# A change to a kernel

A Trainium2 kernel in Tile. Each change is traced through the code before it is run; then its result is given, and at the end why.

## The inputs

From the reference program:

~~~python
D_MODEL = 1024
BATCH = 1
SEQ = 1024
DEPTH = 2
DEC_BATCH = 8
DEC_SEQ = 1
PAST_LEN = 8192
PAGE_SIZE = 128
N_EVEN = (DEPTH + 1) // 2
N_ODD = DEPTH // 2
HGRN_WIDTH = D_MODEL // 2
HGRN_EXPAND = 128
HGRN_HEADS = HGRN_WIDTH // HGRN_EXPAND
HGRN_DK = HGRN_EXPAND
HGRN_DV = HGRN_WIDTH // HGRN_HEADS
HGRN_CHUNK = 64
CONF_WIDTH = D_MODEL - HGRN_WIDTH
CONF_KERNEL = 31
SC_WIDTH = D_MODEL
SC_KERNEL = 3
D_FF = 256 * math.ceil(8 * D_MODEL / 3 / 256)
EVEN_IN = 4 * HGRN_WIDTH + 2 * CONF_WIDTH
ALPHA = (2 * DEPTH) ** 0.25
BETA = (8 * DEPTH) ** -0.25
LN_EPS = 1e-5
RMS_EPS = 1e-6
kernel_name = "hgrn2_conformer_shortconv_hybrid_step"
_drawn_inputs = setup_inputs
def setup_inputs(seed: int = 0) -> dict:
    key = jax.random.key(seed)
    ks = jax.random.split(key, 32)
    nrm = lambda k, shp, s: jax.random.normal(k, shp, jnp.float32) * s
    d = D_MODEL
    even_col_scale = jnp.concatenate([
        jnp.ones((2 * HGRN_WIDTH,)), jnp.full((HGRN_WIDTH,), BETA), jnp.ones((HGRN_WIDTH,)),
        jnp.full((CONF_WIDTH,), BETA), jnp.ones((CONF_WIDTH,))]).astype(jnp.float32)
    sc_col_scale = jnp.concatenate([jnp.ones((2 * SC_WIDTH,)), jnp.full((SC_WIDTH,), BETA)]).astype(jnp.float32)
    return {
        "x_prompt": nrm(ks[0], (BATCH, SEQ, d), 1.0),
        "x_sample": nrm(ks[1], (DEC_BATCH, DEC_SEQ, d), 1.0),
        "state_hgrn": nrm(ks[2], (N_EVEN, DEC_BATCH, HGRN_HEADS, HGRN_DK, HGRN_DV), 0.3),
        "state_conf": nrm(ks[3], (N_EVEN, DEC_BATCH, CONF_KERNEL - 1, CONF_WIDTH), 0.5),
        "state_sconv": nrm(ks[4], (N_ODD, DEC_BATCH, SC_KERNEL - 1, SC_WIDTH), 0.5),
        "w_in_even": nrm(ks[5], (N_EVEN, d, EVEN_IN), d ** -0.5) * even_col_scale,
        "w_out_even": nrm(ks[6], (N_EVEN, HGRN_WIDTH + CONF_WIDTH, d), (HGRN_WIDTH + CONF_WIDTH) ** -0.5 * BETA),
        "hgrn_lb_logits": nrm(ks[7], (N_EVEN, HGRN_WIDTH), 0.1),
        "hgrn_gnorm_w": 1.0 + nrm(ks[8], (N_EVEN, HGRN_DV), 0.05),
        "conf_dw_w": nrm(ks[9], (N_EVEN, CONF_KERNEL, CONF_WIDTH), CONF_KERNEL ** -0.5),
        "conf_dw_b": nrm(ks[10], (N_EVEN, CONF_WIDTH), 0.02),
        "conf_ln_w": 1.0 + nrm(ks[11], (N_EVEN, CONF_WIDTH), 0.05),
        "conf_ln_b": nrm(ks[12], (N_EVEN, CONF_WIDTH), 0.02),
        "sc_w_in": nrm(ks[13], (N_ODD, d, 3 * SC_WIDTH), d ** -0.5) * sc_col_scale,
        "sc_conv_w": nrm(ks[14], (N_ODD, SC_KERNEL, SC_WIDTH), SC_KERNEL ** -0.5),
        "sc_w_out": nrm(ks[15], (N_ODD, SC_WIDTH, d), SC_WIDTH ** -0.5 * BETA),
        "ffn_w1": nrm(ks[16], (DEPTH, d, D_FF), d ** -0.5),
        "ffn_w3": nrm(ks[17], (DEPTH, d, D_FF), d ** -0.5 * BETA),
        "ffn_w2": nrm(ks[18], (DEPTH, D_FF, d), D_FF ** -0.5 * BETA),
        "ln_mix_w": 1.0 + nrm(ks[19], (DEPTH, d), 0.05),
        "ln_mix_b": nrm(ks[20], (DEPTH, d), 0.02),
        "ln_ffn_w": 1.0 + nrm(ks[21], (DEPTH, d), 0.05),
        "ln_ffn_b": nrm(ks[22], (DEPTH, d), 0.02),
    }
def setup_inputs(seed=0):
    import zlib
    import numpy as np
    out = dict(_drawn_inputs(seed))
    spreads = {}
    factors = {'hgrn_gnorm_w': 4.875, 'conf_dw_b': 3.933, 'conf_ln_w': 4.021, 'conf_ln_b': 8.0}
    for name, (base, spread) in spreads.items():
        noise = np.random.default_rng([zlib.crc32(name.encode()), seed]).standard_normal(out[name].shape)
        drawn = base * np.exp(spread * noise) if base else spread * noise
        out[name] = __import__('jax').numpy.asarray(drawn.astype(out[name].dtype))
    for name, factor in factors.items():
        out[name] = (out[name] * factor).astype(out[name].dtype)
    return out
~~~

## The kernel

This version passes the check below.

~~~python
from contextlib import ExitStack
import numpy as np
import concourse.bass as bass
import concourse.tile as tile
from concourse import mybir
from concourse._compat import with_exitstack
F32 = mybir.dt.float32
F32R = mybir.dt.float32r
U8 = mybir.dt.uint8
AF = mybir.ActivationFunctionType
ALU = mybir.AluOpType
PSUM = bass.MemoryType.PSUM
P = 128
D = 1024
SEQ = 1024
NS = 8
T = SEQ + NS
CH = ((0, 384), (384, 768), (768, 1032))
NK = D // P
DFF = 2816
NF = DFF // P
ALPHA = 4.0 ** 0.25
LN_EPS = 1e-5
RMS_EPS = 1e-6
DK = 128
KW = 31
O_BUFS = 8
W_BUFS = 3
SM_BUFS = 3
H_BUFS = 16
SL_BUFS = 6
R_BUFS = 4
WARM = 16
NFIRST = 3
M1 = 2
HD_BUFS = 12
HB_BUFS = 18
HC_BUFS = 24
TP_BUFS = 4
LATER = 1500
DVE_AFFINE = (0,)
DVE_AFFINE_LAST = (5, 6, 7)
SCRIPT = ("S00 C00 X1 C20 S10 C10 S20 G20 C30 S30 X2 C0b S0b G00 G30 G10 L0 Y0 S1b C1b P0 N0 S2b U U U "
          "U C2b S3b D C3b U U U U G01 D G21 G3b G11 L1 G02 G12 G22 R1 L2 Y1 P1 Y2 R2 N1 P2 N2")
NEARLY = 4 * SCRIPT.count("D")
LEVELS = (1, 2, 4, 8, 16, 32, 64)
V_LNMW, V_LNMB, V_LNFW, V_LNFB = 0, 16, 32, 48
V_DWB, V_CLW, V_CLB, V_GN, V_LB, V_SC, V_DW = 64, 68, 72, 76, 77, 81, 105
NV = V_DW + KW * 4
@with_exitstack
def trunk(ctx: ExitStack, tc: tile.TileContext, xT, win0, wout0, win1, wout1, w1, w3, w2, vecs, sh, scf, ssc,
          masks, eye, yT, hp, cp_o, sp_o, hs, cs_o, ss_o):
    nc = tc.nc
    VE, SC, GP, PE = nc.vector, nc.scalar, nc.gpsimd, nc.tensor
    const = ctx.enter_context(tc.tile_pool(name="const", bufs=1))
    big = ctx.enter_context(tc.tile_pool(name="big", bufs=1))
    lnp = ctx.enter_context(tc.tile_pool(name="lnp", bufs=2))
    wsp = ctx.enter_context(tc.tile_pool(name="wsp", bufs=W_BUFS))
    mmp = ctx.enter_context(tc.tile_pool(name="mmp", bufs=8 - SM_BUFS, space=PSUM))
    smp = ctx.enter_context(tc.tile_pool(name="smp", bufs=SM_BUFS, space=PSUM))
    r0, r2 = (big.tile([P, NK, CH[c][1] - CH[c][0]], F32, name=f"r{c}") for c in (0, 2))
    rc = [r0, None, r2]
    ut = r2.rearrange("p k t -> p (k t)")
    hid = []
    X = [[big.tile([P, 4, 384], F32R, name=f"x{c}{n}") for n in ("ha", "hb", "la", "lb")] for c in (0, 1)]
    x2h = big.tile([P, NK, CH[2][1] - CH[2][0]], F32R, name="x2h")
    x2l = big.tile([P, NK, CH[2][1] - CH[2][0]], F32R, name="x2l")
    def xp(k, c):
        if c == 2:
            return x2h[:, k, :], x2l[:, k, :]
        return X[c][k // 4][:, k % 4, :], X[c][2 + k // 4][:, k % 4, :]
    def load_r(c):
        a, b = CH[c]
        if c == 1:
            rc[1] = big.tile([P, NK, 384], F32, name="r1")
        nc.sync.dma_start(rc[c], xT[:, NK * a:NK * b].rearrange("p (k t) -> p k t", k=NK))
    def load_x(c, n):
        a, b = CH[c]
        src = xT[:, NK * a:NK * b].rearrange("p (k t) -> p k t", k=NK)
        for k in range(0, NK, n):
            if c == 0:
                raw = rc[0][:, k:k + n]
            else:
                raw = wsp.tile([P, NK * P], F32, name="raw", bufs=R_BUFS)
                raw = raw[:, :n * (b - a)].rearrange("p (k t) -> p k t", k=n)
            nc.sync.dma_start(raw, src[:, k:k + n, :])
            for j in range(n):
                split(*xp(k + j, c), raw[:, j])
            yield
    def split(hi, lo, src):
        SC.copy(hi, src)
        VE.tensor_tensor(lo, src, hi.bitcast(F32), ALU.subtract)
    wpools = [wsp]
    def unit_tiles():
        pool = wpools.pop(0)
        wpools.append(pool)
        raw = pool.tile([P, NK * P], F32, name="raw", bufs=R_BUFS if pool is wsp else W_BUFS)
        return raw.rearrange("p (k f) -> p k f", f=P), *(pool.tile([P, NK, P], F32R, name=n, bufs=W_BUFS) for n in ("wh", "wl"))
    def load_unit(src, kt, n=NK):
        raw, wh, wl = unit_tiles()
        src = src.rearrange("p (k f) -> p k f", f=P)
        for k in range(0, kt, n):
            e = min(k + n, kt)
            nc.sync.dma_start(raw[:, k:e], src[:, k:e])
            split(wh[:, k:e], wl[:, k:e], raw[:, k:e])
        return wh, wl, kt
    def mm(unit, c, parts=None):
        wh, wl, kt = unit
        ps = mmp.tile([P, 512], F32, name="mm")[:, :CH[c][1] - CH[c][0]]
        for k in range(kt):
            h, l = (parts or xp)(k, c)
            PE.matmul(ps, wl[:, k, :], h, start=k == 0, stop=False)
            PE.matmul(ps, wh[:, k, :], l, start=False, stop=False)
            PE.matmul(ps, wh[:, k, :], h, start=False, stop=k == kt - 1)
        return ps
    on1k = const.tile([P, P], F32, name="on1k")
    VE.memset(on1k, 1.0 / D)
    warm = smp.tile([P, 512], F32, name="sm")
    for _ in range(WARM):
        PE.matmul(warm[:, :P], on1k, on1k, start=True, stop=True)
    first_x = load_x(0, 2)
    next(first_x)
    first_unit = [load_unit(win0[4], NK, 4)]
    for _ in first_x:
        pass
    vec = const.tile([P, NV], F32, name="vec")
    nc.gpsimd.dma_start(vec, vecs)
    ident = const.tile([P, P], F32, name="ident")
    nc.gpsimd.dma_start(ident, eye)
    layer0 = ctx.enter_context(ExitStack())
    own = layer0.enter_context(tc.tile_pool(name="own", bufs=1))
    mk = own.tile([P, 7, 192], U8, name="mk")
    mkd = own.tile([P, 384], U8, name="mkd")
    mraw = big.tile([P, 8, 64], F32, name="mraw", tag="r1")
    nc.gpsimd.dma_start(mraw, masks)
    on512 = own.tile([P, P], F32, name="on512")
    VE.memset(on512, 1.0 / 512)
    ones = const.tile([P, 1], F32, name="ones")
    VE.memset(ones, 1.0)
    mhalf = const.tile([P, 8], F32, name="mhalf")
    VE.memset(mhalf, -0.5)
    GP.tensor_copy(mk.rearrange("p l (c i) -> p l c i", i=64),
                   mraw[:, 0:7, :].unsqueeze(2).broadcast_to([P, 7, 3, 64]))
    GP.tensor_copy(mkd.rearrange("p (c i) -> p c i", i=P), ident.unsqueeze(1).broadcast_to([P, 3, P]))
    lbl = vec[:, V_LB:V_LB + 4]
    lb = const.tile([P, 4], F32, name="lb")
    oml = const.tile([P, 4], F32, name="oml")
    lbt = const.tile([P, 4], F32, name="lbt")
    VE.tensor_tensor(lb, lbl, lbl, ALU.subtract)
    SC.activation(lbt, lb, AF.Exp)
    VE.reciprocal(lb, lbt)
    VE.tensor_tensor(lbt, lb, lbt, ALU.mult)
    VE.tensor_tensor(lb, lbt, lbt, ALU.subtract)
    VE.tensor_scalar(oml, lb, -1.0, 1.0, ALU.mult, ALU.add)
    def col(i):
        return vec[:, i:i + 1]
    def rsqrt_small(dst, src, scale, eps, n, p=P):
        VE.tensor_scalar(dst, src, scale, eps, ALU.mult, ALU.add)
        GP.tensor_tensor(dst, dst, mhalf[:p, :n], ALU.pow)
    steps = []
    def tick():
        if steps and next(steps[0], steps) is steps:
            steps.pop(0)
    def finish():
        while steps:
            tick()
    def begin(g):
        steps.append(g)
        if len(steps) == 1:
            tick()
    def normalise(pairs, w, onesm, denom, last=False):
        acc = lnp.tile([P, 2, 384], F32, name="acc")
        mu = smp.tile([P, 512], F32, name="sm")[:, :w]
        n = len(pairs) - last
        VE.tensor_tensor(acc[:, :, :w], pairs[0], pairs[1], ALU.add)
        for v2 in pairs[2:n]:
            VE.tensor_tensor(acc[:, :, :w], acc[:, :, :w], v2, ALU.add)
        VE.tensor_tensor(acc[:, 0, :w], acc[:, 0, :w], acc[:, 1, :w], ALU.add)
        PE.matmul(mu, onesm, acc[:, 0, :w], start=True, stop=not last)
        if last:
            VE.tensor_tensor(acc[:, 1, :w], pairs[-1][:, 0], pairs[-1][:, 1], ALU.add)
            PE.matmul(mu, onesm, acc[:, 1, :w], start=False, stop=True)
        yield
        nb = 4 if w == 384 else 3
        bw = w // nb
        st = smp.tile([P, 512], F32, name="sm")
        rs = lnp.tile([P, 4], F32, name="rs")
        acc2 = lnp.tile([P, 2, 384], F32, name="acc")
        for j, v2 in enumerate(pairs):
            VE.tensor_tensor(v2, v2, mu.unsqueeze(1).broadcast_to([P, 2, w]), ALU.subtract)
            if j == 0:
                sq = acc2
            elif last and j == 2:
                sq = lnp.tile([P, 2, 384], F32, name="acc")
            else:
                sq = lnp.tile([P, 2, 384], F32, name="sq", bufs=1)
            SC.square(sq[:, :, :w], v2)
            if j and not last:
                VE.tensor_tensor(acc2[:, :, :w], acc2[:, :, :w], sq[:, :, :w], ALU.add)
            if last or j == len(pairs) - 1:
                z = sq if last else acc2
                VE.tensor_tensor(z[:, 0, :w], z[:, 0, :w], z[:, 1, :w], ALU.add)
                for i in range(nb):
                    k = 4 * i + j if last else i
                    PE.matmul(st[:bw, k:k + 1], z[:, 0, i * bw:(i + 1) * bw], ones, start=True, stop=True)
        var = st[:bw, :nb]
        if last:
            var = rs[:bw, :nb]
            VE.tensor_reduce(var, st[:bw, :4 * nb].rearrange("p (i j) -> p i j", j=4), mybir.AxisListType.X, ALU.add)
        rsqrt_small(rs[:bw, :nb], var, 1.0 / denom, LN_EPS, nb, bw)
        yield
        pb = smp.tile([P, 512], F32, name="sm")[:, :w]
        for i in range(nb):
            PE.matmul(pb[:, i * bw:(i + 1) * bw], rs[:bw, i:i + 1].broadcast_to([bw, P]), ident[:bw, :bw],
                      start=True, stop=True)
        for j, v2 in enumerate(pairs):
            VE.tensor_tensor(v2, v2, pb.unsqueeze(1).broadcast_to([P, 2, w]), ALU.mult)
            if j % 2:
                yield
    def layer_norm(c, wi, bi, out=None):
        a, b = CH[c]
        view = rc[c]
        last = out is not None and c == 2
        yield from normalise([view[:, j:j + 2, :] for j in range(0, NK, 2)], b - a, on1k, D, last)
        for k in range(NK):
            v = view[:, k, :]
            if k in (DVE_AFFINE_LAST if last else DVE_AFFINE):
                VE.tensor_scalar(v, v, col(wi + k), col(bi + k), ALU.mult, ALU.add)
            else:
                SC.activation(v, v, AF.Identity, bias=col(bi + k), scale=col(wi + k))
            if out is None:
                split(*xp(k, c), v)
            elif k % 2:
                nc.sync.dma_start(out[:, NK * a:NK * b].rearrange("p (k t) -> p k t", k=NK)[:, k - 1:k + 1, :],
                                  view[:, k - 1:k + 1, :])
            if k % 2:
                yield
    def residual(m, c, ps, first):
        v = rc[c][:, m, :]
        if first:
            VE.scalar_tensor_tensor(v, v, ALPHA, ps, ALU.mult, ALU.add)
        else:
            VE.tensor_tensor(v, v, ps, ALU.add)
    def out_proj(wsrc, chunks):
        for m in range(NK):
            u = load_unit(wsrc[m], NK)
            for c in chunks:
                residual(m, c, mm(u, c), True)
            tick()
    def ffn_up(tile_of, l, m, chunks, put, table=True):
        sl = {}
        u = load_unit(w1[l, m], NK)
        for c in chunks:
            s = tile_of(CH[c][1] - CH[c][0])
            ps = mm(u, c)
            if table:
                SC.activation(s, ps, AF.Silu)
            else:
                SC.activation(s, ps, AF.Sigmoid)
                VE.tensor_tensor(s, ps, s, ALU.mult)
            sl[c] = s
        tick()
        u = load_unit(w3[l, m], NK)
        for c in chunks:
            s = sl[c]
            VE.tensor_tensor(s, mm(u, c), s, ALU.mult)
            split(*put(m, c), s)
        tick()
    def ffn_down(l, ms, chunks, get, first):
        n = len(ms)
        for m in range(NK):
            u = load_unit(w2[l, m][:, ms[0] * P:(ms[0] + n) * P], n)
            for c in chunks:
                ps = mm(u, c, lambda k, c: get(ms[k], c))
                residual(m, c, ps, c in first)
    with tc.tile_pool(name="hg", bufs=1) as hg, tc.tile_pool(name="hg2", bufs=2) as hg2:
        S_end = hg.tile([P, 4, P], F32, name="S_end")
        sc_bufs = [hg.tile([P, 384], F32, name=f"sc{i}") for i in range(2)]
        for t in sc_bufs:
            VE.memset(t, 0.0)
        uhist = hg.tile([P, 4, 30], F32, name="uhist")
        ctile = {}
        uts_used = {1: [], 2: []}
        otile = {}
        def hgrn(h, g, f, q, k, v):
            nch = 2 if g == 2 else 3
            W = nch * P
            sc_buf = sc_bufs[h % 2]
            fp, qp, kp = f[:, :W], q[:, :W], k[:, :W]
            ps = smp.tile([P, 512], F32, name="sm")
            for c in range(nch):
                s = slice(c * P, (c + 1) * P)
                PE.matmul(ps[:, s], kp[:, s], qp[:, s], start=True, stop=True)
            VE.copy_predicated(sc_buf[:, :W], mkd[:, :W], ps[:, :W])
            VE.tensor_tensor(qp, qp, fp, ALU.mult)
            tots = hg.tile([P, 384], F32, name="tots")
            tot, off = fp, 0
            for li, hh in enumerate(LEVELS):
                nb = W // (2 * hh)
                ps = smp.tile([P, 512], F32, name="sm")
                sr = P - hh if hh >= 8 else P
                for c in range(nch):
                    qr = qp[:, c * P:(c + 1) * P].rearrange("p (b two i) -> p b two i", two=2, i=hh)[:, :, 1, :]
                    PE.matmul(ps[:sr, c * 64:(c + 1) * 64].rearrange("p (b i) -> p b i", i=hh),
                              kp[:, c * P:c * P + sr], qr, start=True, stop=True)
                if hh == 64:
                    SC.copy(sc_buf[0:64, :W].rearrange("p (c t) -> p c t", c=nch)[:, :, 64:P],
                            ps[0:64, :W // 2].rearrange("p (c t) -> p c t", c=nch))
                else:
                    dst = sc_buf[:sr, :W].rearrange("p (b two i) -> p b two i", two=2, i=hh)[:, :, 1, :]
                    VE.copy_predicated(dst, mk[:sr, li, :W // 2].rearrange("p (b i) -> p b i", i=hh),
                                       ps[:sr, :W // 2].rearrange("p (b i) -> p b i", i=hh))
                t2 = tot.rearrange("p (b two) -> p b two", two=2)
                q4 = qp.rearrange("p (b two i) -> p b two i", two=2, i=hh)[:, :, 1, :]
                k4 = kp.rearrange("p (b two i) -> p b two i", two=2, i=hh)[:, :, 0, :]
                VE.tensor_tensor(q4, q4, t2[:, :, 0:1].broadcast_to([P, nb, hh]), ALU.mult)
                VE.tensor_tensor(k4, k4, t2[:, :, 1:2].broadcast_to([P, nb, hh]), ALU.mult)
                ntot = tots[:, off:off + nb]
                VE.tensor_tensor(ntot, t2[:, :, 0], t2[:, :, 1], ALU.mult)
                tot, off = ntot, off + nb
            Vt = hg.tile([P, 3, P], F32, name="Vt", bufs=2)
            Kt = hg.tile([P, 3, P], F32, name="Kt", bufs=2)
            for src, dst in ((v, Vt), (kp, Kt)):
                ps = smp.tile([P, 512], F32, name="sm")
                for c in range(nch):
                    PE.transpose(ps[:, c * P:(c + 1) * P], src[:, c * P:(c + 1) * P], ident)
                SC.copy(dst[:, :nch, :], ps[:, :W].rearrange("p (c k) -> p c k", k=P))
            Ss = hg.tile([P, 3, P], F32, name="Ss", bufs=2)
            ps = smp.tile([P, 512], F32, name="sm")
            for c in range(nch):
                PE.matmul(ps[:, c * P:(c + 1) * P], Kt[:, c, :], Vt[:, c, :], start=True, stop=True)
            S_prev = S_end[:, h, :]
            prev = None if g == 0 else S_prev
            for c in range(nch):
                u = ps[:, c * P:(c + 1) * P]
                dst = Ss[:, c, :]
                if prev is None:
                    SC.copy(dst, u)
                else:
                    VE.scalar_tensor_tensor(dst, prev, tot[:, c:c + 1], u, ALU.mult, ALU.add)
                prev = dst
            o = hg.tile([P, 384], F32, name="o", bufs=O_BUFS)
            rs = hg2.tile([P, 6], F32, name="hrs")
            po = smp.tile([P, 512], F32, name="sm")
            for c in range(nch):
                s = slice(c * P, (c + 1) * P)
                S0 = Ss[:, c - 1, :] if c else (None if g == 0 else S_prev)
                PE.matmul(po[:, s], sc_buf[:, s], Vt[:, c, :], start=True, stop=S0 is None)
                if S0 is not None:
                    PE.matmul(po[:, s], qp[:, s], S0, start=False, stop=True)
                osq = hg2.tile([P, P], F32, name="osq")
                SC.activation(osq, po[:, s], AF.Square, accum_out=rs[:, c:c + 1])
            SC.copy(o[:, :W], po[:, :W])
            rsqrt_small(rs[:, :nch], rs[:, :nch], 1.0 / P, RMS_EPS, nch)
            for c in range(nch):
                s = slice(c * P, (c + 1) * P)
                SC.activation(o[:, s], o[:, s], AF.Copy, scale=rs[:, c:c + 1])
            SC.copy(S_prev, Ss[:, nch - 1, :])
            if g == 2:
                nc.sync.dma_start(hp[h], S_prev)
                fs, qs, ks, vs = (z[:, W:W + NS] for z in (f, q, k, v))
                ps = smp.tile([P, 512], F32, name="sm")
                PE.transpose(ps[:NS, 0:P], vs, ident)
                PE.transpose(ps[:NS, P:2 * P], ks, ident)
                kv = hg.tile([NS, 2, P], F32, name="kv")
                SC.copy(kv, ps[:NS, 0:2 * P].rearrange("p (a k) -> p a k", k=P))
                po = smp.tile([P, 512], F32, name="sm")
                osm = o[:, W:W + NS]
                for b0 in range(0, NS, 4):
                    bs = slice(b0, b0 + 4)
                    vm = hg.tile([NS, 4, P], F32, name="vm")
                    S0t = hg.tile([P, 4, P], F32, name="S0t")
                    nc.sync.dma_start(S0t, sh[h][:, bs])
                    VE.tensor_tensor(vm, kv[:, 0:1, :].broadcast_to([NS, 4, P]),
                                     ident[:NS, bs].unsqueeze(2).broadcast_to([NS, 4, P]), ALU.mult)
                    for b in range(4):
                        SC.activation(S0t[:, b], S0t[:, b], AF.Copy, scale=fs[:, b0 + b:b0 + b + 1])
                    ps = smp.tile([P, 512], F32, name="sm")
                    pv = ps.rearrange("p (b v) -> p b v", v=P)
                    PE.matmul(pv, kv[:, 1, :], vm, start=True, stop=True)
                    VE.tensor_tensor(S0t, S0t, pv, ALU.add)
                    nc.sync.dma_start(hs[h][:, bs], S0t)
                    for b in range(4):
                        PE.matmul(po[:, b0 + b:b0 + b + 1], S0t[:, b, :], qs[:, b0 + b:b0 + b + 1], start=True, stop=True)
                SC.copy(osm, po[:, :NS])
                ssq = hg.tile([P, NS], F32, name="ssq")
                SC.square(ssq, po[:, :NS])
                st = smp.tile([P, 512], F32, name="sm")
                PE.matmul(st[:NS, 8:9], ssq, ones, start=True, stop=True)
                rsqrt_small(rs[:NS, 5:6], st[:NS, 8:9], 1.0 / P, RMS_EPS, 1, NS)
                PE.matmul(st[:, 16:16 + NS], rs[:NS, 5:6].broadcast_to([NS, P]), ident[:NS, :NS], start=True, stop=True)
                VE.tensor_tensor(osm, osm, st[:, 16:16 + NS], ALU.mult)
            otile[h, g] = o
        def head_units(h, gs):
            tiles = {g: [hg2.tile([P, 384], F32, name=n) for n in ("f", "q", "k", "v")] for g in gs}
            u = first_unit.pop() if first_unit else load_unit(win0[4 + h], NK)
            for g in gs:
                w = CH[g][1] - CH[g][0]
                f, k = tiles[g][0][:, :w], tiles[g][2][:, :w]
                ps = mm(u, g)
                SC.activation(f, ps, AF.Sigmoid)
                SC.activation(k, ps, AF.Sigmoid, scale=-1.0)
                SC.activation(f, f, AF.Identity, bias=lb[:, h:h + 1], scale=oml[:, h:h + 1])
                SC.activation(k, k, AF.Copy, scale=oml[:, h:h + 1])
            u = load_unit(win0[h], NK)
            for g in gs:
                q = tiles[g][1][:, :CH[g][1] - CH[g][0]]
                ps = mm(u, g)
                SC.activation(q, ps, AF.Sigmoid)
                VE.scalar_tensor_tensor(q, ps, DK ** -0.5, q, ALU.mult, ALU.mult)
            u = load_unit(win0[8 + h], NK)
            for g in gs:
                SC.copy(tiles[g][3][:, :CH[g][1] - CH[g][0]], mm(u, g))
            return tiles
        def put_y(k, c, y):
            split(*xp(k, c), y)
        def gate_units(h, gs):
            u = load_unit(win0[12 + h], NK)
            for g in gs:
                w = CH[g][1] - CH[g][0]
                ps = mm(u, g)
                gt = hg2.tile([P, 384], F32, name="ct")[:, :w]
                SC.activation(gt, ps, AF.Sigmoid)
                VE.scalar_tensor_tensor(gt, ps, col(V_GN), gt, ALU.mult, ALU.mult)
                o = otile[h, g]
                W = 256 if g == 2 else 384
                pt = smp.tile([P, 512], F32, name="sm")
                for c in range(0, W, P):
                    PE.transpose(pt[:, c:c + P], o[:, c:c + P], ident)
                VE.tensor_tensor(o[:, :W], pt[:, :W], gt[:, :W], ALU.mult)
                if g == 2:
                    VE.tensor_tensor(o[:, W:w], o[:, W:w], gt[:, W:w], ALU.mult)
        def conv(i, gs, u, acc):
            w = sum(CH[g][1] - CH[g][0] for g in gs)
            W = w - NS if 2 in gs else w
            VE.tensor_scalar(acc[:, :w], u[:, 30:30 + w], col(V_DW + 30 * 4 + i), col(V_DWB + i), ALU.mult, ALU.add)
            for d in range(1, KW):
                lo = d if gs[0] == 0 else 0
                VE.scalar_tensor_tensor(acc[:, lo:W], u[:, 30 + lo - d:30 + W - d], col(V_DW + (30 - d) * 4 + i),
                                        acc[:, lo:W], ALU.mult, ALU.add)
            if 2 in gs:
                st = hg.tile([P, NS, 30], F32, name="stc", tag="vm")
                nc.sync.dma_start(st, scf[i])
                nw = hg.tile([P, NS, 30], F32, name="ncs", tag="S0t")
                SC.copy(nw[:, :, 0:29], st[:, :, 1:30])
                SC.copy(nw[:, :, 29], u[:, 30 + W:30 + W + NS])
                nc.sync.dma_start(cs_o[i], nw)
                nc.sync.dma_start(cp_o[i], u[:, W:W + 30])
                dw = vec[:, V_DW:V_DW + 120].rearrange("p (j i) -> p i j", i=4)[:, i, :]
                VE.tensor_tensor(st, st, dw.unsqueeze(1).broadcast_to([P, NS, 30]), ALU.mult)
                ts = hg.tile([P, NS], F32, name="tcs")
                VE.tensor_reduce(ts, st, mybir.AxisListType.X, ALU.add)
                VE.tensor_tensor(acc[:, W:W + NS], acc[:, W:W + NS], ts, ALU.add)
        def conv_units(i, gs):
            off, w = {}, 0
            for g in gs:
                off[g] = 30 + w
                w += CH[g][1] - CH[g][0]
            if (gs, i // 2) not in ctile:
                t = hg.tile([P, 2, w], F32, name=f"cc{len(gs)}", bufs=2)
                ctile[gs, i // 2] = t
                for g in gs:
                    ctile[g, i // 2] = t[:, :, off[g] - 30:off[g] - 30 + CH[g][1] - CH[g][0]]
            n = 2112 // (30 + w)
            j = (30 + w) * (len(uts_used[len(gs)]) % n)
            uts_used[len(gs)].append(j)
            u_t = ut[:, j:j + 30 + w]
            parts = {g: u_t[:, off[g]:off[g] + CH[g][1] - CH[g][0]] for g in gs}
            u = load_unit(win0[20 + i], NK)
            for g in gs:
                SC.activation(parts[g], mm(u, g), AF.Sigmoid)
            u = load_unit(win0[16 + i], NK)
            for g in gs:
                VE.tensor_tensor(parts[g], mm(u, g), parts[g], ALU.mult)
            if gs[0]:
                SC.copy(u_t[:, 0:30], uhist[:, i, :])
            else:
                SC.copy(uhist[:, i, :], u_t[:, 384:414])
            p = tc.cur_priority
            tc.cur_priority = p + LATER
            conv(i, gs, u_t, ctile[gs, i // 2][:, i % 2, :])
            tc.cur_priority = p
        def conv_finish(g):
            w = CH[g][1] - CH[g][0]
            pairs = [ctile[g, j] for j in range(2)]
            yield from normalise(pairs, w, on512, 512)
            for i in range(4):
                v = pairs[i // 2][:, i % 2, :]
                sg = hg2.tile([P, 384], F32, name="ct")[:, :w]
                SC.activation(sg, v, AF.Sigmoid, bias=col(V_CLB + i), scale=col(V_CLW + i))
                SC.activation(v, v, AF.Identity, bias=col(V_CLB + i), scale=col(V_CLW + i))
                VE.tensor_tensor(v, v, sg, ALU.mult)
                put_y(4 + i, g, v)
                if i % 2:
                    yield
        def part(m, c):
            j = m % 4
            if not hid:
                hid.append(big.tile([P, 8, 384], F32R, name="hid", tag="r1"))
            return hid[0][:, j, :], hid[0][:, 4 + j, :]
        def rest_of_x(c):
            for _ in load_x(c, 2):
                pass
        def ct_tile(w):
            return hg2.tile([P, 384], F32, name="ct")[:, :w]
        early = 0
        for token in SCRIPT.split():
            op, gs = token[0], {"b": (1, 2)}.get(token[-1]) or (int("0" + token[1:][-1:]),)
            g, i = gs[0], int("0" + token[1:-1])
            if op == "S":
                tiles = head_units(i, gs)
                for g in gs:
                    hgrn(i, g, *tiles[g])
            elif op == "C":
                conv_units(i, gs)
            elif op == "G":
                gate_units(i, gs)
            elif op == "L":
                for _ in conv_finish(g):
                    pass
            elif op == "Y":
                for h in range(4):
                    put_y(h, g, otile[h, g][:, :CH[g][1] - CH[g][0]])
            elif op == "X":
                rest_of_x(g)
            elif op == "R":
                load_r(g)
            elif op == "P":
                out_proj(wout0, gs)
            elif op == "N":
                for _ in layer_norm(g, V_LNMW, V_LNMB):
                    pass
            elif op == "U":
                ffn_up(ct_tile, 0, early, (0,), part, False)
                early += 1
            elif op == "D":
                ffn_down(0, list(range(early - 4, early)), (0,), part, (0,) if early == 4 else ())
    layer0.close()
    ALL = (0, 1, 2)
    (X0HA, X0HB, X0LA, X0LB), (X1HA, X1HB, X1LA, X1LB) = X
    def project(pair, T, uv, out, done):
        raws = []
        for w in (*pair, None, None):
            r = wsp.tile([P, NK * P], F32, name="raw", bufs=R_BUFS).rearrange("p (k f) -> p k f", f=P)
            if w is not None:
                nc.sync.dma_start(r, w.rearrange("p (k f) -> p k f", f=P))
            raws.append(r)
        a, b, sa, sb = raws
        lo, hi = slice(0, 4), slice(4, 8)
        def parts(r, n=NK):
            wh = wsp.tile([P, NK, P], F32R, name="wh")
            wl = wsp.tile([P, NK, P], F32R, name="wl")
            split(wh[:, :n], wl[:, :n], r)
            return [(wh[:, s], wl[:, s]) for s in (lo, hi)]
        def product(w, t):
            ps = mmp.tile([P, 512], F32, name="mm")[:, :384]
            for k in range(4):
                PE.matmul(ps, w[1][:, k], t[0][:, k], start=k == 0, stop=False)
                PE.matmul(ps, w[0][:, k], t[1][:, k], start=False, stop=False)
                PE.matmul(ps, w[0][:, k], t[0][:, k], start=False, stop=k == 3)
            return ps
        def put(i, c, x, y, op):
            o = out(i, c)
            VE.tensor_tensor(o, x, y, op)
            done(i, c, o)
        A11, A12 = parts(a)
        u, v = uv
        p1 = product(A11, (X0HA, X0LA))
        SC.copy(u, p1)
        p2 = product(A12, (X0HB, X0LB))
        put(0, 0, u, p2, ALU.add)
        VE.tensor_tensor(sa[:, hi], a[:, lo], b[:, lo], ALU.add)
        VE.tensor_tensor(sa[:, lo], sa[:, hi], b[:, hi], ALU.add)
        S2, S3 = parts(sa)
        p6 = product(S2, T[2])
        VE.tensor_tensor(u, u, p6, ALU.add)
        p7 = product(S3, T[3])
        VE.tensor_tensor(v, p7, u, ALU.subtract)
        VE.tensor_tensor(sb[:, lo], sa[:, lo], a[:, hi], ALU.add)
        VE.tensor_tensor(sb[:, hi], b[:, lo], b[:, hi], ALU.add)
        S4, S1 = parts(sb)
        p3 = product(S4, (X1HB, X1LB))
        VE.tensor_tensor(u, u, p3, ALU.add)
        p5 = product(S1, (X1HA, X1LA))
        put(1, 1, v, p5, ALU.subtract)
        put(0, 1, u, p5, ALU.add)
        A22, _ = parts(b[:, hi], 4)
        p4 = product(A22, T[4])
        put(1, 0, v, p4, ALU.add)
    def add(tile, hi, lo):
        VE.tensor_tensor(tile, hi.bitcast(F32), lo.bitcast(F32), ALU.add)
    def t2_t3(T):
        for k in (slice(0, 2), slice(2, 4)):
            a, b = (lnp.tile([P, 2, 384], F32, name="acc") for _ in "ab")
            c = lnp.tile([P, 2, 384], F32, name="sq", bufs=1)
            add(a, X1HA[:, k], X1LA[:, k])
            add(b, X1HB[:, k], X1LB[:, k])
            VE.tensor_tensor(c, a, b, ALU.subtract)
            split(T[3][0][:, k], T[3][1][:, k], c)
            c = lnp.tile([P, 2, 384], F32, name="sq", bufs=1)
            add(c, X0HA[:, k], X0LA[:, k])
            VE.tensor_tensor(c, c, a, ALU.subtract)
            VE.scalar_tensor_tensor(b, c, -1.0, b, ALU.mult, ALU.subtract)
            split(T[2][0][:, k], T[2][1][:, k], b)
    def t1_t4(T):
        for k in (slice(0, 2), slice(2, 4)):
            a, b = (lnp.tile([P, 2, 384], F32, name="acc") for _ in "ab")
            c = lnp.tile([P, 2, 384], F32, name="sq", bufs=1)
            add(a, X1HA[:, k], X1LA[:, k])
            add(b, X0HA[:, k], X0LA[:, k])
            VE.tensor_tensor(a, b, a, ALU.subtract)
            split(X1HA[:, k], X1LA[:, k], a)
            add(b, X1HB[:, k], X1LB[:, k])
            VE.scalar_tensor_tensor(b, a, -1.0, b, ALU.mult, ALU.subtract)
            add(c, X0HB[:, k], X0LB[:, k])
            VE.tensor_tensor(c, c, b, ALU.add)
            split(T[4][0][:, k], T[4][1][:, k], c)
    class Swiglu:
        def __init__(self, l):
            self.l, self.parts = l, {}
        def up(self, ms, chunks):
            for m in ms:
                ffn_up(self.tmp, self.l, m, chunks, self.put)
        def norm(self, c, out=None):
            begin(layer_norm(c, V_LNFW + 8 * self.l, V_LNFB + 8 * self.l, out))
        def down(self, ms, chunks, first=()):
            n = len(ms)
            q = NK // n
            for m0 in range(0, NK, q):
                raw, wh, wl = unit_tiles()
                src = w2[self.l, m0:m0 + q][:, :, ms[0] * P:(ms[0] + n) * P].rearrange("q p f -> p q f")
                nc.sync.dma_start(raw.rearrange("p (q n) f -> p q (n f)", q=q), src)
                split(wh, wl, raw)
                for j in range(q):
                    u = wh[:, j * n:(j + 1) * n], wl[:, j * n:(j + 1) * n], n
                    for c in chunks:
                        residual(m0 + j, c, mm(u, c, lambda k, c: self.parts[ms[k], c]), c in first)
                tick()
        def head_pool(self, act):
            def put(m, c):
                t = act.tile([P, 2, 384], F32R, name="hd", bufs=HD_BUFS)[:, :, :CH[c][1] - CH[c][0]]
                self.parts[m, c] = t[:, 0], t[:, 1]
                return self.parts[m, c]
            self.put = put
            self.tmp = lambda w: act.tile([P, 386], F32, name="sl", bufs=SL_BUFS)[:, :w]
        def main_pool(self, act):
            def put(m, c):
                self.parts[m, c] = [act.tile([P, 384], F32R, name="hb", bufs=HB_BUFS)[:, :CH[c][1] - CH[c][0]]
                                    for _ in "hl"]
                return self.parts[m, c]
            self.put = put
            self.tmp = lambda w: act.tile([P, 384], F32, name="hb", bufs=HB_BUFS)[:, :w]
            self.short = lambda: act.tile([P, 384], F32, name="tp", bufs=TP_BUFS)
        def up_g(self, m):
            s = {(i, c): self.tmp(384) for i in (0, 1) for c in (0, 1)}
            def step(w, out, done):
                project((w[self.l, m], w[self.l, m + 1]), self.T, (self.short(), self.short()), out, done)
            step(w1, lambda i, c: s[i, c], lambda i, c, p: SC.activation(s[i, c], p, AF.Silu))
            yield
            def gate(i, c, p):
                VE.tensor_tensor(s[i, c], p, s[i, c], ALU.mult)
                split(*self.put(m + i, c), s[i, c])
            step(w3, lambda i, c: self.short(), gate)
            yield
        def main_g(self, first):
            before = None
            for m in range(first, NF, 2):
                steps = self.up_g(m)
                next(steps)
                if before is not None:
                    self.down((before, before + 1), (0, 1))
                next(steps)
                before = m
            self.down((before, before + 1), (0, 1))
        def tail(self, act, first, out):
            def put(m, c):
                self.parts[m, c] = [act.tile([P, 264], F32R, name="hb", bufs=HC_BUFS) for _ in "hl"]
                return self.parts[m, c]
            self.put = put
            self.tmp = lambda w: act.tile([P, 264], F32, name="hb", bufs=HC_BUFS)
            wpools.append(act)
            for m in range(first, NF, 4):
                ms = list(range(m, min(m + 4, NF)))
                self.up(ms, (2,))
                self.down(ms, (2,))
                if m == first:
                    self.norm(0, out)
                    self.norm(1, out)
            wpools.remove(act)
            finish()
            self.norm(2, out)
            if out is not None:
                finish()
    def t_pair(pool, j):
        return [pool.tile([P, 4, 384], F32R, name=f"t{j}{n}") for n in "hl"]
    F0 = Swiglu(0)
    with tc.tile_pool(name="t0", bufs=1, reuse_waits="tile") as tp:
        F0.T = {j: t_pair(tp, j) for j in (2, 3)}
        with tc.tile_pool(name="head0", bufs=1, reuse_waits="tile") as act:
            F0.head_pool(act)
            ms = list(range(NEARLY, NEARLY + 4))
            for c in ALL:
                F0.up(ms[:NFIRST], (c,))
            F0.up(ms[NFIRST:], ALL)
            F0.down(ms, ALL, (1, 2))
            for m in range(0, NEARLY, 4):
                ms = list(range(m, m + 4))
                F0.up(ms, (1, 2))
                if m == 0:
                    t2_t3(F0.T)
                p = tc.cur_priority
                F0.down(ms, (1, 2))
        with tc.tile_pool(name="main0", bufs=1, reuse_waits="tile") as act:
            F0.T[4] = t_pair(act, 4)
            F0.main_pool(act)
            q = tc.cur_priority
            tc.cur_priority = p
            t1_t4(F0.T)
            tc.cur_priority = q
            F0.main_g(NEARLY + 4)
    with tc.tile_pool(name="tail0", bufs=1, reuse_waits="tile") as act:
        F0.tail(act, NEARLY + 4, None)
    with tc.tile_pool(name="mix", bufs=1, reuse_waits="tile") as act:
        T = {j: t_pair(act, j) for j in (2, 3, 4)}
        stt = act.tile([P, NK, 2, NS], F32, name="stt")
        nc.sync.dma_start(stt, ssc)
        nws = act.tile([P, NK, 2, NS], F32, name="nws")
        SC.copy(nws[:, :, 0, :], stt[:, :, 1, :])
        nwp = act.tile([P, NK, 2], F32, name="nwp")
        zhist = act.tile([P, NK, 2], F32, name="zhist")
        zs = {(i, c): act.tile([P, 2 + CH[c][1] - CH[c][0]], F32, name=f"z{i}{c}") for c in ALL for i in range(NK)}
        def ends(i, c):
            z = zs[i, c]
            if c:
                SC.copy(z[:, 0:2], zhist[:, i, :])
            if c < 2:
                SC.copy(zhist[:, i, :], z[:, 384:386])
        def taps(i, c, y):
            w0, w1_, w2_ = (col(V_SC + 8 * j + i) for j in range(3))
            z = zs[i, c]
            w = CH[c][1] - CH[c][0]
            e = w - NS if c == 2 else w
            VE.tensor_scalar(y, z[:, 2:2 + w], w2_, None, ALU.mult)
            for d, wd in ((1, w1_), (2, w0)):
                lo = d if c == 0 else 0
                VE.scalar_tensor_tensor(y[:, lo:e], z[:, 2 + lo - d:2 + e - d], wd, y[:, lo:e], ALU.mult, ALU.add)
            if c == 2:
                s = y[:, e:w]
                VE.scalar_tensor_tensor(s, stt[:, i, 1, :], w1_, s, ALU.mult, ALU.add)
                VE.scalar_tensor_tensor(s, stt[:, i, 0, :], w0, s, ALU.mult, ALU.add)
                SC.copy(nws[:, i, 1, :], z[:, 2 + e:2 + w])
                SC.copy(nwp[:, i, :], z[:, e:2 + e])
        def two(name, bufs):
            t = lnp.tile([P, 2, 384], F32, name=name, bufs=bufs)
            return t[:, 0], t[:, 1]
        def mix1(i, chunks):
            u = load_unit(win1[8 + i], NK)
            for c in chunks:
                SC.copy(zs[i, c][:, 2:], mm(u, c))
            tick()
            u = load_unit(win1[16 + i], NK)
            ys = {}
            for c in chunks:
                z = zs[i, c]
                VE.tensor_tensor(z[:, 2:], mm(u, c), z[:, 2:], ALU.mult)
                ends(i, c)
                ys[c] = two("acc", 2)[0][:, :CH[c][1] - CH[c][0]]
                taps(i, c, ys[c])
            tick()
            u = load_unit(win1[i], NK)
            for c in chunks:
                VE.tensor_tensor(zs[i, c][:, 2:], mm(u, c), ys[c], ALU.mult)
            tick()
        def mix_g(i):
            def z(m, c):
                return zs[i + m, c][:, 2:]
            project((win1[8 + i], win1[9 + i]), T, two("acc", 2), z, lambda m, c, p: None)
            def gate(m, c, p):
                VE.tensor_tensor(z(m, c), p, z(m, c), ALU.mult)
            project((win1[16 + i], win1[17 + i]), T, two("acc", 2), lambda m, c: two("sq", 1)[0], gate)
            for m in (0, 1):
                for c in (0, 1):
                    ends(i + m, c)
            def last(m, c, p):
                taps(i + m, c, last.y)
                VE.tensor_tensor(z(m, c), p, last.y, ALU.mult)
            def out(m, c):
                o, last.y = two("sq", 1)
                return o
            project((win1[i], win1[1 + i]), T, two("acc", 2), out, last)
        def parts_of(c):
            for k in range(NK):
                split(*xp(k, c), zs[k, c][:, 2:])
        mix1(0, (0, 1))
        t2_t3(T)
        mix1(1, (0, 1))
        finish()
        t1_t4(T)
        for i in range(0, NK, 2):
            if i:
                mix_g(i)
            for j in (i, i + 1):
                mix1(j, (2,))
            if i == NK - 2:
                for c in ALL:
                    parts_of(c)
        nc.sync.dma_start(ss_o, nws)
        nc.sync.dma_start(sp_o, nwp)
    F1 = Swiglu(1)
    with tc.tile_pool(name="t1", bufs=1, reuse_waits="tile") as tp:
        F1.T = {j: t_pair(tp, j) for j in (2, 3)}
        with tc.tile_pool(name="head1", bufs=1, reuse_waits="tile") as act:
            F1.head_pool(act)
            ms = list(range(4))
            for c in ALL:
                out_proj(wout1, (c,))
                finish()
                begin(layer_norm(c, V_LNMW + 8, V_LNMB + 8))
                if c:
                    F1.up(ms[:NFIRST], (c - 1,))
            finish()
            F1.up(ms[:NFIRST], (2,))
            F1.up(ms[NFIRST:], ALL)
            t2_t3(F1.T)
            p = tc.cur_priority
            F1.down(ms, ALL, ALL)
        with tc.tile_pool(name="main1", bufs=1, reuse_waits="tile") as act:
            F1.T[4] = t_pair(act, 4)
            F1.main_pool(act)
            q = tc.cur_priority
            tc.cur_priority = p
            t1_t4(F1.T)
            tc.cur_priority = q
            F1.main_g(4)
    with tc.tile_pool(name="tail1", bufs=1, reuse_waits="tile") as act:
        F1.tail(act, 4, yT)
def _masks():
    m = np.zeros((P, 8, 64), np.float32)
    s = np.arange(P)
    for li, h in enumerate(LEVELS):
        t = np.arange(P).reshape(-1, 2, h)[:, 1, :].reshape(-1)
        ok = (s[:, None] // (2 * h) == t[None, :] // (2 * h)) & (s[:, None] % (2 * h) < h)
        m[:, li, :] = ok
    return m
def _units(w):
    K, N = w.shape
    return np.ascontiguousarray(w.reshape(K // P, P, N // P, P).transpose(2, 1, 0, 3)).reshape(N // P, P, K)
def _cols(v):
    return v.reshape(-1, P).T
def kernel(**inputs):
    import concourse.bacc as bacc
    from concourse.bass_utils import run_bass_kernel_spmd
    I = {k: np.asarray(v) for k, v in inputs.items()}
    x = np.concatenate([I["x_prompt"][0], I["x_sample"][:, 0]], axis=0)
    vecs = np.concatenate([_cols(I[n]) for n in (
        "ln_mix_w", "ln_mix_b", "ln_ffn_w", "ln_ffn_b", "conf_dw_b", "conf_ln_w", "conf_ln_b", "hgrn_gnorm_w",
        "hgrn_lb_logits", "sc_conv_w", "conf_dw_w")], axis=1)
    arrays = {
        "xT": np.concatenate([x[a:b].T.reshape(NK, P, b - a).transpose(1, 0, 2).reshape(P, -1) for a, b in CH], axis=1),
        "win0": _units(I["w_in_even"][0]), "wout0": _units(I["w_out_even"][0]),
        "win1": _units(I["sc_w_in"][0]), "wout1": _units(I["sc_w_out"][0]),
        "w1": np.stack([_units(w) for w in I["ffn_w1"]]), "w3": np.stack([_units(w) for w in I["ffn_w3"]]),
        "w2": np.stack([_units(w) for w in I["ffn_w2"]]),
        "vecs": vecs,
        "sh": I["state_hgrn"][0].transpose(1, 2, 0, 3),
        "scf": I["state_conf"][0].reshape(NS, 30, 4, P).transpose(2, 3, 0, 1),
        "ssc": I["state_sconv"][0].reshape(NS, 2, NK, P).transpose(3, 2, 1, 0),
        "masks": _masks(), "eye": np.eye(P, dtype=np.float32),
    }
    outs = {"yT": (P, NK * T), "hp": (4, P, P), "cp": (4, P, 30), "sp": (P, NK, 2), "hs": (4, P, NS, P),
            "cs": (4, P, NS, 30), "ss": (P, NK, 2, NS)}
    nc = bacc.Bacc("TRN2", target_bir_lowering=False, num_devices=1, dynamic_dma_scratch_size=4096)
    feeds, args = {}, []
    for n, a in arrays.items():
        a = np.ascontiguousarray(a)
        feeds["in_" + n] = a
        args.append(nc.dram_tensor("in_" + n, a.shape, mybir.dt.from_np(a.dtype), kind="ExternalInput").ap())
    for n, s in outs.items():
        args.append(nc.dram_tensor("out_" + n, s, F32, kind="ExternalOutput").ap())
    with tile.TileContext(nc) as tc:
        trunk(tc, *args)
    res = run_bass_kernel_spmd(nc, [feeds], core_ids=[0]).results[0]
    g = {n: np.asarray(res["out_" + n]) for n in outs}
    y = np.concatenate([g["yT"][:, NK * a:NK * b].reshape(P, NK, b - a).transpose(1, 0, 2).reshape(D, b - a)
                        for a, b in CH], axis=1)
    return (
        np.ascontiguousarray(y[:, :SEQ].T)[None],
        np.ascontiguousarray(y[:, SEQ:].T)[:, None],
        g["hp"][None, None],
        np.ascontiguousarray(g["cp"].reshape(512, 30).T)[None, None],
        np.ascontiguousarray(g["sp"].transpose(2, 1, 0).reshape(2, D))[None, None],
        np.ascontiguousarray(g["hs"].transpose(2, 0, 1, 3))[None],
        np.ascontiguousarray(g["cs"].transpose(2, 3, 0, 1).reshape(NS, 30, 512))[None],
        np.ascontiguousarray(g["ss"].transpose(3, 2, 1, 0).reshape(NS, 2, D))[None],
    )
~~~

## The check

Each version is built for the chip and then run in the instruction-level simulator with its race detector on. The run must end, and the outputs must be finite and agree with the reference within bounds. A version can fail by a data race, a semaphore race, a deadlock, NaN or inf, wrong values, a read of memory that it has not written, or a refusal by the build. The simulator fills memory that was never written with NaN and refuses most reads of bytes that still belong to an earlier tile. Tile gives a tile its slot at its first write; tiles of one tag take their slots in the order in which the code first writes them, while other ready work may be reordered; a deadlock over slots is found when the kernel is built.

## Change 1, to the kernel above

~~~diff
--- before.py
+++ after.py
@@ -791,19 +791,37 @@
         def parts_of(c):
             for k in range(NK):
                 split(*xp(k, c), zs[k, c][:, 2:])
+        def t_steps():
+            for k in (0, 2):
+                (B11, B21), (B12, B22) = ((rc[c][:, k:k + 2], rc[c][:, 4 + k:6 + k]) for c in (0, 1))
+                ks = slice(k, k + 2)
+                a, b = (lnp.tile([P, 2, 384], F32, name="acc") for _ in "ab")
+                VE.tensor_tensor(a, B12, B22, ALU.subtract)
+                split(T[3][0][:, ks], T[3][1][:, ks], a)
+                yield
+                VE.tensor_tensor(b, B11, B12, ALU.subtract)
+                split(X1HA[:, ks], X1LA[:, ks], b)
+                yield
+                a = lnp.tile([P, 2, 384], F32, name="sq", bufs=1)
+                VE.scalar_tensor_tensor(a, b, -1.0, B22, ALU.mult, ALU.subtract)
+                split(T[2][0][:, ks], T[2][1][:, ks], a)
+                yield
+                b = lnp.tile([P, 2, 384], F32, name="acc")
+                VE.tensor_tensor(b, B21, a, ALU.add)
+                split(T[4][0][:, ks], T[4][1][:, ks], b)
+                yield
         mix1(0, (0, 1))
-        t2_t3(T)
         mix1(1, (0, 1))
         finish()
-        t1_t4(T)
-        for i in range(0, NK, 2):
-            if i:
-                mix_g(i)
-            for j in (i, i + 1):
-                mix1(j, (2,))
-            if i == NK - 2:
-                for c in ALL:
-                    parts_of(c)
+        begin(t_steps())
+        for i in range(NK):
+            mix1(i, (2,))
+        finish()
+        parts_of(2)
+        for i in range(2, NK, 2):
+            mix_g(i)
+        parts_of(0)
+        parts_of(1)
         nc.sync.dma_start(ss_o, nws)
         nc.sync.dma_start(sp_o, nwp)
     F1 = Swiglu(1)
@@ -812,14 +830,14 @@
         with tc.tile_pool(name="head1", bufs=1, reuse_waits="tile") as act:
             F1.head_pool(act)
             ms = list(range(4))
-            for c in ALL:
+            for c in (2, 0, 1):
                 out_proj(wout1, (c,))
                 finish()
                 begin(layer_norm(c, V_LNMW + 8, V_LNMB + 8))
-                if c:
-                    F1.up(ms[:NFIRST], (c - 1,))
+            F1.up(ms[:NFIRST], (2,))
+            F1.up(ms[:NFIRST], (0,))
             finish()
-            F1.up(ms[:NFIRST], (2,))
+            F1.up(ms[:NFIRST], (1,))
             F1.up(ms[NFIRST:], ALL)
             t2_t3(F1.T)
             p = tc.cur_priority
~~~

### Trace

1. The diff, in order.
 - A generator `t_steps` is added. It uses `lnp` tags "acc" (2 slots) and "sq" (1 slot), reads `rc[0]` and `rc[1]`, and writes T[2], T[3], T[4] and `X1HA/X1LA`.
 - The calls `t2_t3(T)` and `t1_t4(T)` leave the mix block. `begin(t_steps())` follows `finish()`.
 - The loop over i is split. All eight `mix1(i, (2,))` come first, then `finish()` and `parts_of(2)`, then `mix_g(i)` for i = 2, 4, 6, then `parts_of(0)` and `parts_of(1)`. This touches `zs`, `zhist`, `nws`, `nwp`, `x2h/x2l` and X.
 - In head1 the chunk order becomes (2, 0, 1). `F1.up` of the first three m runs for chunk 2, then 0, then, after `finish()`, 1. This touches tags "hd" and "sl".

2. Algebra of `t_steps`. In the old helpers, T3 is X1A − X1B. T1 is X0A − X1A, written over X1A. T2 is −T1 − X1B, and T4 is X0B + T2. The new lines give a = B12 − B22 into T[3], b = B11 − B12 into `X1HA`, a = −b − B22 into T[2], and b = B21 + a into T[4]. The unpacking yields (rc[0] k, rc[0] 4+k) and (rc[1] k, rc[1] 4+k), which match X's A and B halves under `X[c][k // 4][:, k % 4, :]`. The formulas agree.

3. Do `rc[0]` and `rc[1]` hold the same x as the X pairs? `layer_norm` applies the affine step to `v = view[:, k, :]` in place and then runs `split(*xp(k, c), v)`, so both hold the normalised value. In `tail`, norms 0 and 1 finish before `self.norm(2, out)`. The next writer of `rc` is `residual` in `out_proj(wout1, ...)`, after the mix block. `rc[1]` was bound by `load_r(1)` at token R1. This closes.

4. Is `X1HA` overwritten while its original value is still needed? The chunk-1 reads by `mm` are in `mix1(0, (0, 1))` and `mix1(1, (0, 1))`, both written earlier. Later `mix1(i, (2,))` reads only `x2h/x2l` through `xp(k, 2)`. `project` wants T1 there, in `product(S1, (X1HA, X1LA))`. This closes.

5. Slots of "acc" when steps interleave with `mix1`. `begin` runs step 1, where a is written and split.
 - i = 0: the tick after unit 1 writes b. Unit 2 then writes ys, taking a's slot, and a has already been read. The next tick writes "sq", reading b. The tick after unit 3 writes the new b in the old b's slot, and the old b's last reader has already been written.
 - i = 1: a takes the slot of ys, whose last read was the multiply before the previous tick, or that of the last b, whose split was issued earlier. ys(1) is written next, then b in a slot whose last reader is earlier in the code. The next tick reads b into "sq".
 - i = 2: the last "acc" is written from "sq".
 Each waited slot has its last reader earlier in the code, so no cycle forms. The steps end during i = 2 of eight, and `finish()` would drain them in any case.

6. Moved `mix1(i, (2,))`. Its second unit runs `ends(i, c)` with c = 2:
 `if c: SC.copy(z[:, 0:2], zhist[:, i, :])`.
 Who writes `zhist[:, i, :]`? The only writer is `if c < 2: SC.copy(zhist[:, i, :], z[:, 384:386])`, in `ends` with c = 0 or 1.
 - i = 0: `mix1(0, (0, 1))` calls `ends(0, 0)` and then `ends(0, 1)`, so `zhist[:, 0]` is written before the loop.
 - i = 1: `mix1(1, (0, 1))` does the same for column 1.
 - i = 2: chunks 0 and 1 of i = 2 are handled only in `mix_g(2)`, by `for m in (0, 1): for c in (0, 1): ends(i + m, c)`. In the old loop `if i: mix_g(i)` stood before `mix1(j, (2,))`. In the new code all of `for i in range(NK): mix1(i, (2,))` precedes the first `mix_g(2)`.
 So `ends(2, 2)` copies `zhist[:, 2, :]` with no earlier write to those 2 columns. The last trip, i = 7, is the same: `zhist[:, 7]` is first written in `mix_g(6)`.

7. Could another line fill `zhist`? The tile is declared as `zhist = act.tile([P, NK, 2], F32, name="zhist")`. There is no memset and no DMA into it; `stt` gets one, `zhist` does not. Tile orders a read after earlier writes in the code, not after later ones, so `mix_g(2)` cannot be hoisted in front to feed the read. The later `ends(2, 0)` becomes a write after that read.

8. What do those bytes hold? Pool "mix" opens where tail0, and before it t0, head0, main0 and the hg pools, have been closed. In "mix", T takes 3 × 2 × 4 × 384 × 4 = 36,864 bytes. With `stt` and `nws` at 512 each and `nwp` at 64, `zhist` lies near 38,000 bytes into the pool if laid out in declaration order. At the same depth tail0 had 24 × 1,056 = 25,344 bytes of "hb" plus nine 4,096-byte unit tiles, 62,208 in all, and t0 with head0's "hd" had 24,576 + 36,864. The bytes at that depth were written by earlier tiles. The read of `zhist[:, 2, :]` is therefore of another tile's leftover bytes, or at best of unwritten ones. The simulator's refusal applies at the ScalarE copy itself.

9. Would the values matter anyway? `taps(2, 2, y)` reads `z[:, 2 + lo - d:2 + e - d]` with lo = 0, d = 1 and 2. Columns 0 and 1 of z enter the first two prompt columns of chunk 2, and z feeds `parts_of(2)`. The fault would reach yT, but the read comes first.

10. `parts_of(2)` before `mix_g`: `x2h/x2l` have no further readers in `mix_g`, since `product` uses only X0, X1 and T. `parts_of(0)` and `parts_of(1)` stay after `mix_g(6)`. The order is sound.

11. Head1: `out_proj(wout1, (c,))` reads `xp(k, c)` and updates `rc[c]`. `finish()` ends the previous norm before the next begins. With order (2, 0, 1), norms 2 and 0 are complete before `F1.up(..., (2,))` and `(0,)`, and norm 1 is complete after the second `finish()`, before `(1,)`. "hd" tiles total 9 + 3 = 12, equal to `HD_BUFS = 12`. No fault here.

12. Ranking. The `t_steps` algebra, its slots and the head1 reordering hold. The one fault is certain on every schedule: for i = 2 to 7, `SC.copy(z[:, 0:2], zhist[:, i, :])` precedes the only writer of those columns. It is forecast to be met as a read of bytes not written under this tile, ahead of any NaN or wrong output.

Verdict before the run: it reads memory that it has not written, or goes out of bounds (chance of passing: 2 in 100).

### Result

The version read memory that it had not written, or went out of bounds.

~~~text
RuntimeError: Attempt to read data for sbuf tensor zhist_12299 (id: 1231) accessed memory that's potentially conflicting with
  - wh_12079 (line 98, id: 1202)
~~~

## Trying a fix

Steps 6 to 8 found it: zhist_12299 (id 1231) is `zhist`, and wh_12079 (id 1202, line 98) is the earlier owner of its bytes. A repair must supply columns 2 to 7 before `ends(i, 2)`; `rc[1]` still holds the needed x, and `mix1` both weight units.

~~~diff
--- before.py
+++ after.py
@@ -754,10 +754,22 @@
             t = lnp.tile([P, 2, 384], F32, name=name, bufs=bufs)
             return t[:, 0], t[:, 1]
+        def hist(u):
+            wh, wl, _ = u
+            ps = mmp.tile([P, 512], F32, name="mm")[:, :2]
+            for k in range(NK):
+                h = rc[1][:, k, 382:384]
+                PE.matmul(ps, wl[:, k, :].bitcast(F32), h, start=k == 0, stop=False)
+                PE.matmul(ps, wh[:, k, :].bitcast(F32), h, start=False, stop=k == NK - 1)
+            return ps
         def mix1(i, chunks):
             u = load_unit(win1[8 + i], NK)
+            if i > 1:
+                SC.copy(zhist[:, i, :], hist(u))
             for c in chunks:
                 SC.copy(zs[i, c][:, 2:], mm(u, c))
             tick()
             u = load_unit(win1[16 + i], NK)
+            if i > 1:
+                VE.tensor_tensor(zhist[:, i, :], hist(u), zhist[:, i, :], ALU.mult)
             ys = {}
             for c in chunks:
~~~

For i = 2 to 7 both factors of the last two chunk-1 columns are now formed from `rc[1]`, whose next writer is `out_proj`, so `zhist` is written before `ends(i, 2)`; `mix_g` later rewrites it in order. No SBUF is added, and each `hist` takes one of five "mm" banks and frees it at once. The risk is the two-column F32 matmul on bitcast F32R weights, which the build might refuse; the split parts sum to the weight, so values should agree. Chance of passing: 85 in 100.

The patched version passed the check.

The run passed, so the two-column F32 matmuls on bitcast weights build and agree within bounds; the patched version was not run on a chip. The patch cures the fault: columns 2 to 7 of `zhist` are written before `ends(i, 2)`. It keeps the hoist, `t_steps` and the head1 order, and adds 192 small matmuls whose columns `mix_g` forms again. Its added lines were run only together.

## Why change 1 failed

The check supplies the rule: most reads of bytes that still belong to an earlier tile are refused, this ScalarE copy's among them. Tile orders a read after earlier writes in the code only. Before change 1 these lines were protected because `mix_g(i)` stood before `mix1(j, (2,))`. By the code, a chip would be harmed too: stale bytes would enter `taps` as convolution history and reach `yT`.

The trace in hindsight. The forecast before the first run was right. Step 6 decided it, step 7 excluded any other writer, and the message settles step 8's alternative, "or at best of unwritten ones", in favour of an earlier tile's bytes. The sums recount correctly: 36,864 for T, 62,208 for the tail pool, 12 "hd" tiles. The patched version keeps `t_steps`, the chunk-2 `ys` on the "acc" tag, the early `parts_of(2)` and the head1 order, so its pass agrees with steps 2 to 5, 10 and 11.

To carry over. When one chunk's work is hoisted out of a loop ahead of the other chunks, list each history or carry tile it reads and find, index by index, which call writes that slice first; a prologue may cover only the first indices.
